# A change to a kernel

A Trainium2 kernel in raw Bass. Each change is traced through the code before it is run; then its result is given, and at the end why.

## The inputs

From the reference program:

~~~python
D_MODEL = 1024
BATCH = 1
SEQ = 512
DEPTH = 1
D_MIX = D_MODEL
M_HEADS = 4
M_HEAD_DIM = 128
D_MLSTM = M_HEADS * M_HEAD_DIM
D_GMLP = D_MIX - D_MLSTM
G_GROUPS = 4
G_DIM = D_GMLP // G_GROUPS
CHUNK = 128
CONV_K = 4
N_EXPERTS = 32
TOP_K = 4
D_FF = D_MODEL
SWIGLU_LIMIT = 7.0
SWIGLU_ALPHA = 1.702
MOE_BLOCK = 128
EPS = 1e-6
PROJ_SIZES = (D_MLSTM, D_MLSTM, D_MLSTM, D_MLSTM, M_HEADS, M_HEADS, D_GMLP, D_GMLP)
D_PROJ = sum(PROJ_SIZES)
kernel_name = "hybrid_mlstm_gmlp_moe"
_drawn_inputs = setup_inputs
def setup_inputs(seed: int = 0) -> dict:
    key = jax.random.key(seed)
    ks = jax.random.split(key, 24)
    nrm = lambda k, shape, s: jax.random.normal(k, shape, jnp.float32) * s
    L = DEPTH
    return {
        "x": nrm(ks[0], (BATCH, SEQ, D_MODEL), 1.0),
        "norm1_gain": 1.0 + nrm(ks[1], (L, D_MODEL), 0.05),
        "w_in": nrm(ks[2], (L, D_MODEL, D_PROJ), D_MODEL ** -0.5),
        "conv_qk": nrm(ks[3], (L, CONV_K, 2 * D_MLSTM), CONV_K ** -0.5),
        "b_igate": nrm(ks[4], (L, M_HEADS), 0.1),
        "b_fgate": jnp.linspace(3.0, 6.0, M_HEADS, dtype=jnp.float32)[None] + nrm(ks[5], (L, M_HEADS), 0.1),
        "mlstm_norm_gain": 1.0 + nrm(ks[6], (L, M_HEADS, M_HEAD_DIM), 0.05),
        "gmlp_ln_gain": 1.0 + nrm(ks[7], (L, D_GMLP), 0.05),
        "w_spatial": nrm(ks[8], (L, G_GROUPS, CHUNK, CHUNK), CHUNK ** -0.5),
        "b_spatial": 1.0 + nrm(ks[9], (L, G_GROUPS, CHUNK), 0.1),
        "gmlp_out_gain": 1.0 + nrm(ks[10], (L, D_GMLP), 0.05),
        "w_out": nrm(ks[11], (L, D_MIX, D_MODEL), D_MIX ** -0.5),
        "norm2_gain": 1.0 + nrm(ks[12], (L, D_MODEL), 0.05),
        "w_router": nrm(ks[13], (L, D_MODEL, N_EXPERTS), D_MODEL ** -0.5),
        "b_router": nrm(ks[14], (L, N_EXPERTS), 0.01),
        "w_up": nrm(ks[15], (L, N_EXPERTS, D_MODEL, 2 * D_FF), D_MODEL ** -0.5),
        "b_up": nrm(ks[16], (L, N_EXPERTS, 2 * D_FF), 0.02),
        "w_down": nrm(ks[17], (L, N_EXPERTS, D_FF, D_MODEL), D_FF ** -0.5),
        "b_down": nrm(ks[18], (L, N_EXPERTS, D_MODEL), 0.02),
        "final_gain": 1.0 + nrm(ks[19], (D_MODEL,), 0.05),
    }
def setup_inputs(seed=0):
    import zlib
    import numpy as np
    out = dict(_drawn_inputs(seed))
    spreads = {}
    factors = {'b_igate': 64.0, 'b_up': 6.246, 'b_down': 7.218}
    for name, (base, spread) in spreads.items():
        noise = np.random.default_rng([zlib.crc32(name.encode()), seed]).standard_normal(out[name].shape)
        drawn = base * np.exp(spread * noise) if base else spread * noise
        out[name] = __import__('jax').numpy.asarray(drawn.astype(out[name].dtype))
    for name, factor in factors.items():
        out[name] = (out[name] * factor).astype(out[name].dtype)
    return out
~~~

## The kernel

This version passes the check below. Parts that the changes do not touch are left out, as marked.

~~~python
import concourse.bass as bass
from concourse import mybir
from contextlib import ExitStack
f32 = mybir.dt.float32
f16 = mybir.dt.float16
i32 = mybir.dt.int32
u32 = mybir.dt.uint32
ALU = mybir.AluOpType
ACT = mybir.ActivationFunctionType
AXX = mybir.AxisListType.X
P = 128
T = 512
D = 1024
NT = T // P
NK = D // P
H = 4
HD = 128
DH = H * HD
NE = 32
TOPK = 4
BT = 32
# ... lines 22 to 29 left out
def hybrid_layer(nc, x, norm1_gain, w_in, conv_qk, b_igate, b_fgate, mlstm_norm_gain, gmlp_ln_gain,
# ... lines 31 to 33 left out
    with ctx:
        def sb(name, shape, dt=f32):
            return ctx.enter_context(nc.sbuf_tensor(name, shape, dt))
        def sem(name):
            return ctx.enter_context(nc.semaphore(name))
        def sems(name, n):
            return [sem(f"{name}{i}") for i in range(n)]
# ... lines 41 to 46 stand in the diff
        PIECE = 4096
        def up(par):
            return W[par][:, 0:2 * UPH].rearrange("p (k g h c) -> p k g h c", k=NK, g=2, h=2)
        def down(par):
            return W[par][:, 2 * UPH:3 * UPH].rearrange("p (k n) -> p k n", k=NK)
        ident = sb("ident", [P, P])
        n2g = sb("n2g", [P, NK])
# ... lines 54 to 75 left out
        vaug = m(NT * H * 129).rearrange("p (c h d) -> p c h d", c=NT, h=H)
        wspT = m(DH)
        lng = m(DH)
        tri, maskneg = m(P), m(P)
        rowsT = m(60)
        bg = m(8)
        gf = m(32).rearrange("p (c n) -> p c n", c=NT)
        gtmp = m(16).rearrange("p (c h) -> p c h", c=NT)
        lf = m(16)
        rtok = m(16)
        tq = m(64).rearrange("p (q c h) -> p q c h", q=4, c=NT)
        st = m(64)
        R = W[1]
        xnT = R[:, 0:4096].rearrange("p (k t) -> p k t", k=NK)
        HT = R[:, 0:2048].rearrange("p (b k t) -> p b k t", b=2, k=NK)
        HS = R[:, 2048:4096].rearrange("p (b n) -> p b n", b=2)
        qkpre = R[:, 4096:8216].rearrange("p (f t) -> p f t", f=8)
        WT = R[:, 4096:6144].rearrange("p (c n) -> p c n", c=NT)
        kw = R[:, 6144:7680].rearrange("p (c n) -> p c n", c=3)
        logits = misc[:, 1024:1152].rearrange("p (c n) -> p c n", c=NT)
        qkT = R[:, 8216:12312].rearrange("p (f t) -> p f t", f=8)
        osig = R[:, 12312:14360].rearrange("p (c n) -> p c n", c=NT)
        sigtmp = R[:, 12312:13336].rearrange("p (b n) -> p b n", b=2)
        ug = R[:, 14360:16408].rearrange("p (c n) -> p c n", c=NT)
        vg = R[:, 16408:18456].rearrange("p (c n) -> p c n", c=NT)
        G = R[:, 18456:24576]
        xin = G[:, 0:4096].rearrange("p (c n) -> p c n", c=NT)
# ... lines 103 to 107 left out
        AT = G[:, 0:1024].rearrange("p (b n) -> p b n", b=2)
# ... lines 109 to 111 left out
        negM = G[0:H, 4620:5132].rearrange("p (c t) -> p c t", c=NT)
        wr = R[:, 15384:15640].rearrange("p (k n) -> p k n", k=NK)
        rb = R[:, 15640:15672]
        wg = R[:, 13336:13592].rearrange("p (k n) -> p k n", k=NK)
# ... lines 116 to 122 stand in the diff
        S = W[0][:, 2 * UPH:3 * UPH]
        xres = S[:, 0:4096].rearrange("p (c n) -> p c n", c=NT)
        hcat = S[:, 4096:8192].rearrange("p (c n) -> p c n", c=NT)
        vsqj = G[:, 2056:2568]
# ... lines 127 to 132 stand in the diff
        off[0] = 8216
        def r(n):
            off[0] += n
            return R[:, off[0] - n:off[0]]
# ... lines 137 to 147 left out
        G16 = r(768).bitcast(f16).rearrange("p (a g) -> p a g", a=16)
# ... lines 149 to 155 stand in the diff
        tokm = r(16)
        part_i = r(4).bitcast(i32)
# ... lines 158 to 164 stand in the diff
        bbs = r(36)
        expb = r(128)
        late = r(4)
        before, heavier, turnb, turn = r(36), r(32), r(32), r(4)
# ... lines 169 to 173 left out
        iota16 = r(48).bitcast(f16)
        lo16, hi16 = r(8).bitcast(f16), r(8).bitcast(f16)
        tok_s, gate_s = r(48).bitcast(f16)[0:BT, :], r(96)[0:BT, :]
        spread16 = r(64).bitcast(f16)[0:BT, :].rearrange("p (j t) -> p j t", j=H)
        spread = r(128)[0:BT, :].rearrange("p (j t) -> p j t", j=H)
# ... lines 179 to 186 left out
        B = [ctx.enter_context(nc.psum_tensor(f"B{i}", [P, 512], f32)) for i in range(8)]
        s_tile = sems("s_tile", NT)
        s_place, s_atp, s_order = sem("s_place"), sem("s_atp"), sem("s_order")
        s_gb, s_gtab, s_small_tab, s_spread, s_g32 = (sem("s_gb"), sem("s_gtab"), sem("s_small_tab"), sem("s_spread"),
                                                      sem("s_g32"))
# ... lines 192 to 200 stand in the diff
        s_proj, s_pev = sem("s_proj"), sem("s_pev")
        s_conv, s_sig, s_qk = sem("s_conv"), sem("s_sig"), sem("s_qk")
        s_vnm, s_vsq, s_vh = sem("s_vnm"), sem("s_vsq"), sem("s_vh")
        s_wspT, s_wspe, s_wspm = sem("s_wspT"), sem("s_wspe"), sem("s_wspm")
        s_sp, s_hg, s_hsq, s_hgr = sem("s_sp"), sem("s_hg"), sem("s_hsq"), sem("s_hgr")
        s_nm, s_s, s_k = sem("s_nm"), sem("s_s"), sem("s_k")
        s_at, s_e, s_wt, s_kw = sem("s_at"), sem("s_e"), sem("s_wt"), sem("s_kw")
        s_p, s_nd = sem("s_p"), sem("s_nd")
# ... lines 209 to 211 left out
        s_nT, s_nTe, s_lg, s_lge = sem("s_nT"), sem("s_nTe"), sem("s_lg"), sem("s_lge")
        s_rowst = sems("s_rowst", 2)
        s_trash = sem("s_trash")
        s_rc, s_v8, s_ex = sem("s_rc"), sem("s_v8"), sem("s_ex")
# ... lines 216 to 233 left out
        s_xr, s_vr, s_hsr, s_lr, s_hr = sem("s_xr"), sem("s_vr"), sem("s_hsr"), sem("s_lr"), sem("s_hr")
# ... lines 235 to 237 left out
            def link(ins):
                n[0] += 1
                ins.then_inc(ch[name], 1)
                eng.wait_ge(ch[name], n[0])
            return link
        def wcols(c0):
            return w_in[0, :, c0:c0 + 512].rearrange("(k p) n -> p k n", p=P)
# ... lines 245 to 252 left out
        def load_bias_up(eng, par, e):
            src = b_up[0, e].rearrange("e (a j c) -> (e j) a c", j=H, c=128)
            eng.dma_start(bias_up[par][0:P:BT, :].rearrange("p (a c) -> p a c", c=128), src).then_inc(s_bu[par], 16)
        def load_bias_dn(eng, par, e):
            src = b_down[0, e].rearrange("e (j c) -> (e j) c", j=H)
            eng.dma_start(bias_dn[par][0:P:BT, :], src).then_inc(s_bd[par], 16)
        block = ctx.enter_context(nc.Block())
        @block.sync
        def _(sp):
            def load_x(c):
                sp.dma_start(xin[:, c, :], x[0, P * c:P * (c + 1), :]).then_inc(s_tile[c], 16)
# ... lines 264 to 278 stand in the diff
                         yzero.unsqueeze(1).broadcast_to([P, T * TOPK * H * 2 // P, 128])).then_inc(s_yclear, 16)
            sp.wait_ge(s_proj, 24)
# ... lines 281 to 356 left out
        def _(pool):
# ... lines 358 to 360 left out
            pool.affine_select(out=ident[:], in_=ident[:], compare_op=ALU.not_equal, fill=1.0, base=0,
                               pattern=[[-1, P]], channel_multiplier=1).then_inc(s_const, 1)
            pool.memset(wg, 0.0).then_inc(s_const, 1)
            pool.memset(yzero, 0.0).then_inc(s_const, 1)
            link(pool.memset(tri, 1.0))
            pool.affine_select(out=tri, in_=tri, compare_op=ALU.is_ge, fill=0.0, base=0,
                               pattern=[[1, P]], channel_multiplier=-1).then_inc(s_const, 1)
# ... lines 368 to 376 stand in the diff
            for c in range(NT):
                pool.wait_ge(s_xsq, c + 1)
                rstd(st[:, c:c + 1], D, s_xr)
            pool.wait_ge(s_wspe, 1)
            pool.affine_select(out=wspT.rearrange("p (g t) -> p g t", g=H), in_=wspT.rearrange("p (g t) -> p g t", g=H),
                               compare_op=ALU.is_ge, fill=0.0, base=0,
                               pattern=[[0, H], [1, P]], channel_multiplier=-1).then_inc(s_wspm, 1)
# ... lines 384 to 399 left out
            pool.iota(iota_i, pattern=[[1, NBMAX]], base=0, channel_multiplier=0).then_inc(s_rc, 1)
            pool.iota(tokm_i, pattern=[[TOPK * P, NT], [1, TOPK]], base=-TOPK * T, channel_multiplier=TOPK)\
                .then_inc(s_rc, 1)
            pool.iota(part_i[:, 0:1], pattern=[[0, 1]], base=0, channel_multiplier=1).then_inc(s_rc, 1)
            pool.memset(ones, 1.0).then_inc(s_rc, 1)
            pool.memset(ones16, 1.0).then_inc(s_rc, 1)
            pool.memset(zrow, 0.0).then_inc(s_rc, 1)
            link(pool.memset(stri, 1.0))
# ... lines 408 to 417 stand in the diff
                rstd(st[:, 40 + c:41 + c], D, s_hr)
# ... lines 419 to 481 left out
        def _(act):
            link = chained(act, "act")
            rows = rows_src
            for r0, n, src in ((0, 8, norm1_gain[0].rearrange("(k p) -> k p", p=P)), (8, 4, mlstm_norm_gain[0]),
# ... lines 486 to 492 stand in the diff
                               accum_out=st[:, c:c + 1]).then_inc(s_xsq, 1)
# ... lines 494 to 531 stand in the diff
            squares = [None]
            def squares_vg(c):
                act.wait_ge(s_vnm, c + 1)
                after_squares()
                act.activation(vsqj, vg[:, c, :], ACT.Square, bias=st[:, 12 + c:13 + c],
                               accum_out=st[:, 16 + c:17 + c]).then_inc(s_vsq, 1)
                squares[0] = (s_vsq, c + 1)
            def squares_gating(c):
                act.wait_ge(s_hg, c + 1)
                after_squares()
                act.activation(vsqj, hcat[:, c, DH:D], ACT.Square, accum_out=st[:, 20 + c:21 + c]).then_inc(s_hsq, 1)
# ... lines 543 to 591 left out
            with act.Fori(0, total) as g:
                act.wait_ge(m_gl, g + 1)
                act.activation(sg, z[:, 0:256], ACT.Sigmoid, scale=ALPHA).then_inc(m_sg, 1)
            for c in range(NT):
# ... lines 596 to 598 left out
                act.activation(sqf, hfin[:, c, :], ACT.Square, accum_out=st_f[:, c:c + 1]).then_inc(f_sq, 1)
        @block.vector
        def _(dve):
            link = chained(dve, "dve")
# ... lines 603 to 618 stand in the diff
                    V.tensor_tensor(xnT[:, 4 * hf:4 * hf + 4, P * c:P * (c + 1)],
                                    B[6 + hf][:].rearrange("p (k t) -> p k t", k=4),
# ... lines 621 to 639 stand in the diff
                        ins = V.tensor_scalar(qkT[:, f, :], qkpre[:, f, 0:T], w, None, ALU.mult)
                    else:
                        ins = V.scalar_tensor_tensor(qkT[:, f, :], qkpre[:, f, j:j + T], w, qkT[:, f, :],
                                                     ALU.mult, ALU.add)
                    if j < 3:
                        link(ins)
                ins.then_inc(s_conv, 1)
            def silu(f):
# ... lines 648 to 655 stand in the diff
                V.memset(Q, 0.0)
                dve.wait_ge(s_rbT, 1)
                V.tensor_copy(bT, B[4][0:H, :].rearrange("p (c t) -> p c t", c=NT))
                link(V.tensor_copy(cm[0][:, :, 64:192], rT))
                a, d = 0, 1
                while d < P:
# ... lines 662 to 667 stand in the diff
                mpb = mp[:, 0:NT].unsqueeze(2).broadcast_to([H, NT, P])
                Mlb = Ml[:, :].unsqueeze(2).broadcast_to([H, NT, P])
                link(V.tensor_tensor(negM, cm[a][:, :, 64:192], mpb, ALU.max))
                link(V.tensor_scalar(negM, negM, -1.0, None, ALU.mult))
                Qq = [Q[32 * q:32 * q + H, :].rearrange("p (c t) -> p c t", c=NT) for q in range(4)]
                V.tensor_tensor(Qq[0], negM, mpb, ALU.add)
# ... lines 674 to 697 stand in the diff
                link(V.tensor_scalar(vg[:, c, :], vg[:, c, :], st[:, 12 + c:13 + c], st[:, 16 + c:17 + c],
                                     ALU.add, ALU.mult))
# ... lines 700 to 706 stand in the diff
                ins.then_inc(s_hg, 1)
            def gating_norm(c):
                dve.wait_ge(s_hsr, c + 1)
# ... lines 710 to 720 stand in the diff
                dve.wait_ge(s_e, c + 1)
                dve.wait_ge(s_s, c + 1)
                V.tensor_tensor(WT[:, c, :], AT[:, c % 2, :], B[3][:], ALU.mult).then_inc(s_wt, 1)
            def numerators(c):
                if c >= 1:
# ... lines 726 to 732 stand in the diff
                    else:
# ... lines 734 to 737 left out
                        V.tensor_tensor(ND[:, h, :], ND[:, h, :], b[:, 0:129], ALU.add).then_inc(s_nd, 1)
                dve.wait_ge(s_nd, H * (c + 1))
# ... lines 740 to 784 left out
            def norm_evac(c):
                for hf in range(2):
                    dve.wait_ge(s_nT, 2 * c + hf + 1)
                    V.tensor_tensor(hnT[:, c % 2, 4 * hf:4 * hf + 4, :], B[4 + hf][:].rearrange("p (k t) -> p k t", k=4),
# ... lines 789 to 799 stand in the diff
                link(V.max_index(i8[:, c, :], v8[:, c, :], logits[:, c, :]))
                link(V.tensor_copy(idxf[:, c, :], i8[:, c, 0:TOPK]))
                link(V.tensor_tensor(OH[:, c], iota_f[:, 0:NE].unsqueeze(1).broadcast_to([P, TOPK, NE]),
                                     idxf[:, c, :].unsqueeze(2).broadcast_to([P, TOPK, NE]), ALU.is_equal))
                link(V.tensor_reduce(Mk[:, c, :], OH[:, c].rearrange("p k e -> p e k"), AXX, ALU.add))
                V.tensor_copy(Mk16[:, c, :], Mk[:, c, :]).then_inc(s_mk, 1)
# ... lines 806 to 824 left out
            for step, c in ((heads, 0), (vg_mean, 0), (heads_gate, 0), (heads, 1), (heads_gate, 1), (vg_norm, 0),
                            (heads, 2), (vg_mean, 1), (heads_gate, 2), (heads, 3), (vg_norm, 1), (heads_gate, 3),
                            (vg_mean, 2), (gating, 0), (vg_norm, 2), (gating, 1), (gating_norm, 0), (vg_mean, 3),
# ... lines 828 to 840 stand in the diff
                    for j in range(H):
                        q = slice(BT * j, BT * (j + 1))
# ... lines 843 to 850 left out
                if c == NT - 1:
# ... lines 852 to 873 stand in the diff
            dve.wait_ge(s_cnt, 2)
            link(V.scalar_tensor_tensor(rk[:, 3:4], ranks[:, 3:4, 0], 1.0, Mk[:, 3:4, 0], ALU.add, ALU.mult))
            V.tensor_scalar(pick[0][:, 3, :], lanes, rk[:, 3:4], st[:, 43:44], ALU.is_equal, ALU.mult).then_inc(s_pick, 1)
# ... lines 877 to 881 left out
            V.tensor_scalar(nbb[0:NE, P:P + NE], ones[0:NE, 0:NE], late[0:NE, 0:1], None, ALU.mult).then_inc(s_ranked, 1)
# ... lines 883 to 1030 left out
            def add_residual(c):
                dve.wait_ge(s_tile[c], 32)
# ... lines 1033 to 1036 left out
                    .then_inc(f_y, 1)
# ... lines 1038 to 1044 stand in the diff
                final_norm(c)
        @block.tensor
        def _(pe):
# ... lines 1048 to 1054 stand in the diff
                ins.then_inc(s_proj, 1)
# ... lines 1056 to 1065 stand in the diff
                    for k in range(4):
                        ins = nc.tensor.transpose(B[6 + hf][:, P * k:P * (k + 1)],
# ... lines 1068 to 1095 stand in the diff
                    for c in range(NT):
                        mm(B[5][0:H, P * c:P * (c + 1)], rtok[:, H * c:H * (c + 1)], ident[:], start=True, stop=True)
                        ins = mm(B[4][0:H, P * c:P * (c + 1)], lf[:, H * c:H * (c + 1)], tri, start=True, stop=True)
                    ins.then_inc(s_rbT, 1)
                if f == 6:
                    pe.wait_ge(s_q, 1)
                    picks = ident[:].rearrange("p (q n) -> p q n", q=4)[:, :, 0:H]
# ... lines 1103 to 1109 stand in the diff
            def spatial(c):
                pe.wait_ge(s_vh, c + 1)
                pe.wait_ge(*((s_hg, c) if c >= 1 else (s_wspm, 1)))
                for g in range(H):
                    ins = mm(B[7][:, P * g:P * (g + 1)], wspT[:, P * g:P * (g + 1)], vg[:, c, P * g:P * (g + 1)],
                             start=True, stop=True)
# ... lines 1116 to 1126 stand in the diff
                    ins = mm(B[3][:, P * h:P * (h + 1)], qkT[:, H + h, t], qkT[:, h, t], start=True, stop=True)
                ins.then_inc(s_s, 1)
                if c < NT - 1:
                    pe.wait_ge(*((s_kw, H * c) if c >= 1 else (s_wspe, 1)))
# ... lines 1131 to 1133 left out
            def chunk_heads(c):
                pe.wait_ge(s_wt, c + 1)
                if c < NT - 1:
# ... lines 1137 to 1145 stand in the diff
                    if c < NT - 1:
# ... lines 1147 to 1152 stand in the diff
                    pe.wait_ge(s_hTe, 2 * c)
# ... lines 1154 to 1158 left out
            def rank_of(c):
                for d in range(c + 1):
                    ins = mm(B[2][:, NE * c:NE * (c + 1)], stri16 if d == c else ones16, Mk16[:, d, :],
# ... lines 1162 to 1168 stand in the diff
                ins.then_inc(s_cnt, 1)
            def project_out(c):
                pe.wait_ge(s_hTe, 2 * c + 2)
                for n in range(2):
# ... lines 1173 to 1178 stand in the diff
                            ranks_early()
# ... lines 1180 to 1188 stand in the diff
                    pe.wait_ge(s_n2row, 64)
                for hf in range(2):
                    pe.wait_ge(s_h, 2 * c + hf + 1)
                    for k in range(4):
# ... lines 1193 to 1205 stand in the diff
                    pe.wait_ge(s_qk, 8)
                chunk_products(c)
            for c in range(NT):
# ... lines 1209 to 1216 left out
                elif c == 2:
# ... lines 1218 to 1228 stand in the diff
                    for j in range(H):
                        ins = mm(B[3][BT * j:BT * (j + 1), QC * n:QC * (n + 1)]
# ... lines 1231 to 1360 left out
~~~

## The check

Each version is built for the chip and then run in the instruction-level simulator with its race detector on. The run must end, and the outputs must be finite and agree with the reference within bounds. A version can fail by a data race, a semaphore race, a deadlock, NaN or inf, wrong values, a read of memory that it has not written, or a refusal by the build. The simulator fills memory that was never written with NaN and refuses most reads of bytes that still belong to an earlier tile.

## Change 1, to the kernel above

~~~diff
--- before.py
+++ after.py
@@ -41,6 +41,7 @@
         hres = nc.dram_tensor("hres", (NROW, QC), f32, kind="Internal").ap()
         hsrow = nc.dram_tensor("hsrow", (NROW, QC), f32, kind="Internal").ap()
         yrow = nc.dram_tensor("yrow", (YROW, QC), f32, kind="Internal").ap()
+        nmrow = nc.dram_tensor("nmrow", (H, T), f32, kind="Internal").ap()
         WSZ = 24576
         W = [sb("W0", [P, WSZ]), sb("W1", [P, WSZ])]
         UPH = NK * 2 * 512
@@ -116,7 +117,7 @@
         gpart = R[:, 16408:16920]
         fold4 = G[:, 5424:5432]
         yzero = G[:, 5480:5608]
-        sel = G[0:H, 5608:6120].rearrange("p (h t) -> p h t", h=H)
+        NM = G[:, 2568:4616].rearrange("p (h c t) -> p h c t", h=H, c=NT)
         grp = [W[0][:, 4096 * i:4096 * (i + 1)].rearrange("p (k n) -> p k n", k=NK) for i in range(6)]
         VG, VGG, QG, KG, UG, OG = range(6)
         wo = W[0][:, UPH:2 * UPH].rearrange("p (k n) -> p k n", k=NK)
@@ -127,6 +128,7 @@
         sq1k = misc[:, 0:1024]
         wsp_src = ug[:, 0, :].rearrange("p (g s) -> p g s", g=H)
         rows_src = ug[0:60, 1, 0:P]
+        rspread = ug[:, 2, :]
         yfin = W[0][:, 0:16384].rearrange("p (c n) -> p c n", c=NT)
         hfin = W[0][:, 16384:20480].rearrange("p (c n) -> p c n", c=NT)
         grow, sqf, st_f = W[0][:, 20480:21504], W[0][:, 21504:22528], W[0][:, 22528:22532]
@@ -149,7 +151,7 @@
         Ug = r(512).rearrange("p (a t) -> p a t", a=16)
         hnT = R[:, tabs0:tabs0 + 2048].rearrange("p (b k t) -> p b k t", b=2, k=NK)
         Mk = r(128).rearrange("p (c e) -> p c e", c=NT)
-        pos = r(128).rearrange("p (c e) -> p c e", c=NT)
+        strips, fold32 = r(128), r(NE)
         iota_i = r(96).bitcast(i32)
         iota_f = r(96)
         tokm_i = r(16).bitcast(i32)
@@ -158,7 +160,6 @@
         partf = r(4)
         ones = r(128)
         stri = r(128)
-        tre = r(36)
         cnt = r(8)
         cnt_i = cnt.bitcast(i32)
         nbb = r(128 + NE)
@@ -192,9 +193,9 @@
         s_rows, s_wg, s_small, s_late = sem("s_rows"), sem("s_wg"), sem("s_small"), sem("s_late")
         s_grp = sems("s_grp", 6)
         s_wo, s_xres = sem("s_wo"), sem("s_xres")
-        s_const, s_gpart, s_gparte = sem("s_const"), sem("s_gpart"), sem("s_gparte")
-        s_xsq, s_xs, s_xT, s_xTe = sem("s_xsq"), sem("s_xs"), sem("s_xT"), sem("s_xTe")
-        s_rT, s_rTe = sem("s_rT"), sem("s_rTe")
+        s_const, s_strip, s_stripe = sem("s_const"), sem("s_strip"), sem("s_stripe")
+        s_xsq, s_qev, s_xT, s_xTe = sem("s_xsq"), sem("s_qev"), sem("s_xT"), sem("s_xTe")
+        s_rT, s_vg2 = sem("s_rT"), sem("s_vg2")
         s_gates, s_gneg, s_gln, s_lf = sem("s_gates"), sem("s_gneg"), sem("s_gln"), sem("s_lf")
         s_btok, s_rtok, s_rbT, s_q, s_tq, s_tqe = (sem("s_btok"), sem("s_rtok"), sem("s_rbT"), sem("s_q"),
                                                   sem("s_tq"), sem("s_tqe"))
@@ -264,15 +265,20 @@
             def load_group(slot, c0):
                 sp.dma_start(grp[slot], wcols(c0)).then_inc(s_grp[slot], 16)
             load_x(0)
-            load_x(1)
-            load_group(VG, 1024)
-            load_x(2)
-            load_x(3)
+            sp.dma_start(grp[VG][:, 0:4, :], wcols(1024)[:, 0:4, :]).then_inc(s_grp[VG], 16)
+            sp.dma_start(grp[VG][:, 4:8, :], wcols(1024)[:, 4:8, :]).then_inc(s_vg2, 16)
+            for c in range(1, NT):
+                load_x(c)
             load_group(QG, 0)
-            sp.wait_ge(s_const, 6)
+            sp.wait_ge(s_const, 5)
             sp.dma_start(wg[:, :, 0:8], w_in[0, :, 2048:2056].rearrange("(k p) n -> p k n", p=P)).then_inc(s_wg, 16)
             for slot, c0 in ((KG, 512), (OG, 1536), (VGG, 2568), (UG, 2056)):
                 load_group(slot, c0)
+            sp.wait_ge(s_q, 1)
+            sp.dma_start(nmrow.rearrange("h (c t) -> h c t", c=NT), negM).then_inc(s_nm, 16)
+            sp.wait_ge(s_nm, 16)
+            sp.dma_start(NM.rearrange("p h c t -> p (h c t)"),
+                         nmrow.rearrange("(a h) t -> a (h t)", a=1).broadcast_to([P, H * T])).then_inc(s_nm, 16)
             sp.wait_ge(s_proj, 12)
             sp.dma_start(wo, w_out[0].rearrange("(k p) n -> p k n", p=P)).then_inc(s_wo, 16)
             sp.dma_start(yrow[0:T * TOPK * H, :].rearrange("(p r) (a n) -> p (r a) n", p=P, n=128),
@@ -368,9 +374,6 @@
             link(pool.memset(maskneg, 0.0))
             pool.affine_select(out=maskneg, in_=maskneg, compare_op=ALU.is_ge, fill=-BIG, base=0,
                                pattern=[[1, P]], channel_multiplier=-1).then_inc(s_const, 1)
-            link(pool.memset(sel, 0.0))
-            pool.affine_select(out=sel, in_=sel, compare_op=ALU.not_equal, fill=1.0, base=0,
-                               pattern=[[-1, H], [0, P]], channel_multiplier=1).then_inc(s_const, 1)
             def rstd(col, n, done):
                 link(pool.tensor_scalar(col, col, 1.0 / n, EPS, ALU.mult, ALU.add))
                 pool.tensor_tensor(col, col, half[:, 0:col.shape[1]], ALU.pow).then_inc(done, 1)
@@ -408,10 +411,7 @@
             link(pool.affine_select(out=stri, in_=stri, compare_op=ALU.is_gt, fill=0.0, base=0,
                                     pattern=[[1, P]], channel_multiplier=-1))
             pool.tensor_copy(stri16, stri).then_inc(s_rc, 1)
-            link(pool.memset(tre, 1.0))
-            pool.affine_select(out=tre, in_=tre, compare_op=ALU.is_gt, fill=0.0, base=0,
-                               pattern=[[1, 36]], channel_multiplier=-1).then_inc(s_rc, 1)
-            pool.wait_ge(s_rc, 8)
+            pool.wait_ge(s_rc, 7)
             pool.dma_start(hsrow[T * H:NROW, :], zrow).then_inc(s_trash, 16)
             for c in range(NT):
                 pool.wait_ge(s_h2, c + 1)
@@ -486,7 +486,7 @@
                                (12, 4, gmlp_out_gain[0].rearrange("(k p) -> k p", p=P)),
                                (16, 8, norm2_gain[0].rearrange("(k p) -> k p", p=P)),
                                (24, 32, conv_qk[0].rearrange("j (f p) -> (j f) p", p=P)), (56, 4, b_spatial[0])):
-                act.dma_start(rows[r0:r0 + n, :], src).then_inc(s_rows, 16)
+                act.dma_start(rows[r0:r0 + n, :], src).then_inc(s_rows if r0 == 0 else s_small, 16)
             for c in range(NT):
                 act.wait_ge(s_tile[c], 16)
                 act.activation(qkT[:, 2 * c:2 * c + 2, :], xin[:, c, :].rearrange("p (a n) -> p a n", a=2), ACT.Square,
@@ -494,38 +494,31 @@
             act.dma_start(bg[:, 0:4], b_igate.broadcast_to([P, H])).then_inc(s_gb, 16)
             act.dma_start(bg[:, 4:8], b_fgate.broadcast_to([P, H])).then_inc(s_gb, 16)
             act.dma_start(lng, gmlp_ln_gain.broadcast_to([P, DH])).then_inc(s_small, 16)
-            act.dma_start(wsp_src, w_spatial[0].rearrange("g t s -> t g s")).then_inc(s_late, 16)
+            act.dma_start(wsp_src, w_spatial[0].rearrange("g t s -> t g s")).then_inc(s_small, 16)
             for c in range(NT):
                 act.wait_ge(s_proj, 1 + c)
-                act.activation(vaug[:, c, :, 0:HD], B[c % 2][:].rearrange("p (h d) -> p h d", h=H), ACT.Copy)\
-                    .then_inc(s_pev, 1)
-            for n in range(8):
-                act.wait_ge(s_proj, n + 5)
-                act.activation(qkpre[:, n, 3:515], B[n % 2][:], ACT.Copy).then_inc(s_pev, 1)
-                if n == 0:
-                    act.wait_ge(s_gneg, 1)
-                    link(act.activation(gtmp, gtmp, ACT.Exp))
-                    act.activation(gtmp, gtmp, ACT.Ln, bias=1.0).then_inc(s_gln, 1)
-                if n >= 1:
-                    f = n - 1
-                    act.wait_ge(s_conv, f + 1)
-                    if f >= 2:
-                        act.wait_ge(s_qk, f - 1)
-                    act.activation(sigtmp[:, f % 2, :], qkT[:, f, :], ACT.Sigmoid).then_inc(s_sig, 1)
-            act.wait_ge(s_conv, 8)
-            act.wait_ge(s_qk, 6)
-            act.activation(sigtmp[:, 1, :], qkT[:, 7, :], ACT.Sigmoid).then_inc(s_sig, 1)
+                act.wait_ge(s_xr, c + 1)
+                act.activation(vaug[:, c, :, 0:HD], B[c % 2][:].rearrange("p (h d) -> p h d", h=H), ACT.Copy,
+                               scale=st[:, c:c + 1]).then_inc(s_pev, 1)
+            act.wait_ge(s_gneg, 1)
+            link(act.activation(gtmp, gtmp, ACT.Exp))
+            act.activation(gtmp, gtmp, ACT.Ln, bias=1.0).then_inc(s_gln, 1)
+            for f in range(8):
+                act.wait_ge(s_conv, f + 1)
+                if f >= 2:
+                    act.wait_ge(s_qk, f - 1)
+                act.activation(sigtmp[:, f % 2, :], qkT[:, f, :], ACT.Sigmoid).then_inc(s_sig, 1)
             act.wait_ge(s_qk, 8)
             def sigmoid_o(c):
                 act.wait_ge(s_proj, 13 + c)
-                act.activation(osig[:, c, :], B[c % 2][:], ACT.Sigmoid).then_inc(s_pev, 1)
+                act.activation(osig[:, c, :], B[c % 2][:], ACT.Sigmoid, scale=st[:, c:c + 1]).then_inc(s_pev, 1)
             def gelu_vg(c):
                 act.wait_ge(s_proj, 17 + 2 * c)
-                act.activation(vg[:, c, :], B[0][:], ACT.Gelu_apprx_tanh, accum_out=st[:, 8 + c:9 + c])\
-                    .then_inc(s_pev, 1)
+                act.activation(vg[:, c, :], B[0][:], ACT.Gelu_apprx_tanh, scale=st[:, c:c + 1],
+                               accum_out=st[:, 8 + c:9 + c]).then_inc(s_pev, 1)
             def gelu_u(c):
                 act.wait_ge(s_proj, 18 + 2 * c)
-                act.activation(ug[:, c, :], B[1][:], ACT.Gelu_apprx_tanh).then_inc(s_pev, 1)
+                act.activation(ug[:, c, :], B[1][:], ACT.Gelu_apprx_tanh, scale=st[:, c:c + 1]).then_inc(s_pev, 1)
             def after_squares():
                 if squares[0]:
                     act.wait_ge(*squares[0])
@@ -603,16 +596,9 @@
             V = nc.vector
             V.memset(qkpre[:, :, 0:3], 0.0)
             link(V.memset(vaug[:, :, :, HD:HD + 1], 1.0))
-            def x_norm(c):
-                dve.wait_ge(s_xr, c + 1)
-                V.tensor_scalar(xin[:, c, :], xin[:, c, :], st[:, c:c + 1], None, ALU.mult).then_inc(s_xs, 1)
-            for c in range(NT):
-                x_norm(c)
-                if c == 0:
-                    dve.wait_ge(s_rT, 1)
-                    V.tensor_copy(rowsT, B[5][:, 0:60]).then_inc(s_rTe, 1)
-                    dve.wait_ge(s_rTe, 1)
-                    V.tensor_copy(n2g[:], rowsT[:, 16:24])
+            dve.wait_ge(s_rT, 1)
+            link(V.tensor_copy(rowsT[:, 0:8], B[5][:, 0:8]))
+            for c in range(NT):
                 for hf in range(2):
                     i = 2 * c + hf
                     dve.wait_ge(s_xT, i + 1)
@@ -621,19 +607,29 @@
                                     rowsT[:, 4 * hf:4 * hf + 4].unsqueeze(2).broadcast_to([P, 4, P]), ALU.mult)\
                         .then_inc(s_xTe, 1)
             V.tensor_reduce(fold4, ident[:].rearrange("p (a n) -> p n a", a=4)[:, 0:8, :], AXX, ALU.add)
-            dve.wait_ge(s_gpart, 1)
-            V.tensor_copy(gpart, B[4][:]).then_inc(s_gparte, 1)
+            dve.wait_ge(s_strip, 1)
+            V.tensor_copy(gpart, B[4][:]).then_inc(s_stripe, 1)
+            dve.wait_ge(s_rT, 2)
+            link(V.tensor_copy(rowsT[:, 8:60], B[5][:, 72:124]))
+            V.tensor_copy(n2g[:], rowsT[:, 16:24])
+            dve.wait_ge(s_rT, 3)
+            link(V.tensor_copy(rspread, B[2][:]))
             dve.wait_ge(s_gates, 1)
             dve.wait_ge(s_gb, 32)
-            link(V.tensor_tensor(gf, B[5][:, 0:32].rearrange("p (c n) -> p c n", c=NT),
-                                 bg.unsqueeze(1).broadcast_to([P, NT, 8]), ALU.add))
+            dve.wait_ge(s_xr, NT)
+            for c in range(NT):
+                link(V.scalar_tensor_tensor(gf[:, c, :], B[5][:, 8 * c:8 * (c + 1)], st[:, c:c + 1], bg,
+                                            ALU.mult, ALU.add))
             link(V.tensor_scalar(gtmp, gf[:, :, 4:8], -1.0, None, ALU.mult))
             V.tensor_tensor(gtmp, gtmp, gf[:, :, 4:8], ALU.min).then_inc(s_gneg, 1)
             dve.wait_ge(s_gln, 1)
             V.scalar_tensor_tensor(lf.rearrange("p (c h) -> p c h", c=NT), gf[:, :, 4:8], 0.0, gtmp,
                                    ALU.min, ALU.subtract).then_inc(s_lf, 1)
+            def qk_out(f):
+                dve.wait_ge(s_proj, f + 5)
+                V.tensor_tensor(qkpre[:, f, 3:515], B[f % 2][:], rspread, ALU.mult).then_inc(s_qev, 1)
             def conv(f):
-                dve.wait_ge(s_pev, f + 5)
+                dve.wait_ge(s_qev, f + 1)
                 for j in range(4):
                     w = rowsT[:, 24 + 8 * j + f:25 + 8 * j + f]
                     if j == 0:
@@ -648,8 +644,8 @@
                 dve.wait_ge(s_sig, f + 1)
                 V.scalar_tensor_tensor(qkT[:, f, :], qkT[:, f, :], 1.0 if f < 4 else HD ** -0.5,
                                        sigtmp[:, f % 2, :], ALU.mult, ALU.mult).then_inc(s_qk, 1)
-            def gates_rows():
-                rT = B[5][0:H, :].rearrange("p (c t) -> p c t", c=NT)
+            rT = B[5][0:H, :].rearrange("p (c t) -> p c t", c=NT)
+            def gates_scan():
                 V.memset(cm[0][:, :, 0:64], -BIG)
                 V.memset(cm[1][:, :, 0:64], -BIG)
                 V.memset(mp[:, 0:1], 0.0)
@@ -662,6 +658,8 @@
                     link(V.tensor_tensor(cm[1 - a][:, :, 64:192], cm[a][:, :, 64:192], cm[a][:, :, 64 - d:192 - d],
                                          ALU.max))
                     a, d = 1 - a, 2 * d
+                return a
+            def gates_rows(a):
                 for c in range(NT):
                     link(V.tensor_tensor(Ml[:, c:c + 1], mp[:, c:c + 1], cm[a][:, c, 191:192], ALU.max))
                     link(V.tensor_tensor(mp[:, c + 1:c + 2], Ml[:, c:c + 1], bT[:, c, P - 1:P], ALU.add))
@@ -674,24 +672,40 @@
                 V.tensor_tensor(Qq[1], rT, Mlb, ALU.subtract)
                 V.tensor_tensor(Qq[2], mpb, Mlb, ALU.subtract)
                 V.tensor_tensor(Qq[3], negM, bT, ALU.subtract).then_inc(s_q, 1)
-            for f in range(8):
-                if f == 2:
-                    dve.wait_ge(s_btok, 1)
-                    V.tensor_tensor(rtok.rearrange("p (c h) -> p c h", c=NT), gf[:, :, 0:4],
-                                    B[5][:, 0:16].rearrange("p (c h) -> p c h", c=NT), ALU.subtract)\
-                        .then_inc(s_rtok, 1)
-                if f == 3:
-                    gates_rows()
-                if f == 7:
-                    dve.wait_ge(s_wspT, 1)
-                    V.tensor_copy(wspT, B[4][:]).then_inc(s_wspe, 1)
-                conv(f)
-                if f >= 1:
-                    silu(f - 1)
+            qk_out(0)
+            conv(0)
+            qk_out(1)
+            conv(1)
+            silu(0)
+            dve.wait_ge(s_btok, 1)
+            V.tensor_tensor(rtok.rearrange("p (c h) -> p c h", c=NT), gf[:, :, 0:4],
+                            B[5][:, 0:16].rearrange("p (c h) -> p c h", c=NT), ALU.subtract).then_inc(s_rtok, 1)
+            qk_out(2)
+            conv(2)
+            silu(1)
+            scanned = gates_scan()
+            qk_out(3)
+            gates_rows(scanned)
+            qk_out(4)
+            conv(3)
+            silu(2)
+            conv(4)
+            silu(3)
+            qk_out(5)
+            conv(5)
+            silu(4)
+            qk_out(6)
+            conv(6)
+            silu(5)
+            dve.wait_ge(s_wspT, 1)
+            V.tensor_copy(wspT, B[4][:]).then_inc(s_wspe, 1)
+            qk_out(7)
+            conv(7)
+            silu(6)
             silu(7)
-            dve.wait_ge(s_small, 16)
+            dve.wait_ge(s_small, 112)
             def vg_mean(c):
-                dve.wait_ge(s_pev, 17 + 2 * c)
+                dve.wait_ge(s_pev, 9 + 2 * c)
                 V.tensor_scalar(st[:, 12 + c:13 + c], st[:, 8 + c:9 + c], -1.0 / DH, None, ALU.mult).then_inc(s_vnm, 1)
             def vg_norm(c):
                 dve.wait_ge(s_vr, c + 1)
@@ -700,7 +714,7 @@
                 V.tensor_tensor(vg[:, c, :], vg[:, c, :], lng, ALU.mult).then_inc(s_vh, 1)
             def gating(c):
                 dve.wait_ge(s_sp, c + 1)
-                dve.wait_ge(s_pev, 18 + 2 * c)
+                dve.wait_ge(s_pev, 10 + 2 * c)
                 for g in range(H):
                     ins = V.scalar_tensor_tensor(hcat[:, c, DH + P * g:DH + P * (g + 1)], B[7][:, P * g:P * (g + 1)],
                                                  rowsT[:, 56 + g:57 + g], ug[:, c, P * g:P * (g + 1)], ALU.add, ALU.mult)
@@ -710,11 +724,12 @@
                 V.tensor_scalar(hcat[:, c, DH:D], hcat[:, c, DH:D], st[:, 20 + c:21 + c], None, ALU.mult)\
                     .then_inc(s_hgr, 1)
             def exponents(c):
-                dve.wait_ge(s_nm, c + 1)
+                if c == 0:
+                    dve.wait_ge(s_nm, 32)
                 if c >= 2:
                     dve.wait_ge(s_wt, c - 1)
                 for h in range(H):
-                    ins = V.scalar_tensor_tensor(AT[:, c % 2, P * h:P * (h + 1)], B[2][:, P * h:P * (h + 1)],
+                    ins = V.scalar_tensor_tensor(AT[:, c % 2, P * h:P * (h + 1)], NM[:, h, c, :],
                                                  rtok[:, H * c + h:H * c + h + 1], maskneg, ALU.add, ALU.add)
                 ins.then_inc(s_at, 1)
             def weights(c):
@@ -726,7 +741,7 @@
                     dve.wait_ge(s_hm, c)
                 for h in range(H):
                     dve.wait_ge(s_p, H * c + h + 1)
-                    b = B[5 + h % 2]
+                    b = B[(5, 6, 2, 4)[h]]
                     if c == 0:
                         V.tensor_copy(Cst[:, h, :], b[:, 258:387])
                         V.tensor_copy(ND[:, h, :], b[:, 0:129]).then_inc(s_nd, 1)
@@ -789,11 +804,13 @@
                                     n2g[:, 4 * hf:4 * hf + 4].unsqueeze(2).broadcast_to([P, 4, P]), ALU.mult)\
                         .then_inc(s_nTe, 1)
             def top_experts(c):
+                dve.wait_ge(s_strip, c + 2)
+                V.tensor_copy(strips, B[6][:, 0:P]).then_inc(s_stripe, 1)
                 dve.wait_ge(s_lg, c + 1)
                 if c == 0:
                     dve.wait_ge(s_n2row, 64)
                 dve.wait_ge(s_hr, c + 1)
-                V.scalar_tensor_tensor(logits[:, c, :], B[6][:, 0:NE], st[:, 40 + c:41 + c], rb, ALU.mult, ALU.add)\
+                V.scalar_tensor_tensor(logits[:, c, :], B[7][:, 0:NE], st[:, 40 + c:41 + c], rb, ALU.mult, ALU.add)\
                     .then_inc(s_lge, 1)
                 dve.wait_ge(s_lge, c + 1)
                 link(V.max(v8[:, c, :], logits[:, c, :]))
@@ -828,13 +845,32 @@
                             (gating, 2), (vg_norm, 3), (gating_norm, 1), (cat_evac, 0), (gating, 3),
                             (gating_norm, 2), (gating_norm, 3)):
                 step(c)
-            for c in range(NT):
+            def routing_constants():
+                dve.wait_ge(s_rc, 7)
+                V.tensor_copy(iota_f, iota_i)
+                V.tensor_copy(iota16, iota_i)
+                V.tensor_copy(tokm, tokm_i)
+                V.tensor_copy(spread16, ident[0:BT, 0:BT].unsqueeze(1).broadcast_to([BT, H, BT]))
+                V.tensor_copy(spread, ident[0:BT, 0:BT].unsqueeze(1).broadcast_to([BT, H, BT]))
+                V.tensor_scalar(part_i[:, 1:2], part_i[:, 0:1], 5, None, ALU.logical_shift_right)
+                link(V.tensor_scalar(part_i[:, 2:3], part_i[:, 0:1], 31, None, ALU.bitwise_and))
+                link(V.tensor_copy(partf[:, 1:3], part_i[:, 1:3]))
+                link(V.tensor_scalar(partf[:, 3:4], partf[:, 1:2], float(T * TOPK * H), None, ALU.add))
+                V.tensor_scalar(partf[:, 2:3], partf[:, 2:3], float(H), None, ALU.mult)
+                link(V.tensor_copy(partf[:, 0:1], part_i[:, 0:1]))
+                link(V.tensor_scalar(late[:, 1:2], partf[:, 0:1], -2.0, 0.0, ALU.add, ALU.min))
+                V.scalar_tensor_tensor(late[:, 1:2], late[:, 1:2], -4096.0, partf[:, 0:1], ALU.mult, ALU.subtract)
+                link(V.tensor_scalar(expb, ones, partf[:, 0:1], None, ALU.mult))
+                V.tensor_reduce(fold32, ident[:].rearrange("p (a n) -> p n a", a=4), AXX, ALU.add)
+            for c in range(NT):
+                if c >= 1:
+                    norm_evac(c - 1)
+                    top_experts(c - 1)
                 residual(c, 0)
                 if c + 1 < NT:
                     cat_evac(c + 1)
-                if c >= 1:
-                    norm_evac(c - 1)
-                    top_experts(c - 1)
+                if c == 0:
+                    routing_constants()
                 if c == 1:
                     second_gain(0, 0)
                     second_gain(0, 1)
@@ -852,22 +888,6 @@
                     norm_evac(c)
                 if c >= 1:
                     second_gain(c, 1)
-                if c == 0:
-                    dve.wait_ge(s_rc, 8)
-                    V.tensor_copy(iota_f, iota_i)
-                    V.tensor_copy(iota16, iota_i)
-                    V.tensor_copy(tokm, tokm_i)
-                    V.tensor_copy(spread16, ident[0:BT, 0:BT].unsqueeze(1).broadcast_to([BT, H, BT]))
-                    V.tensor_copy(spread, ident[0:BT, 0:BT].unsqueeze(1).broadcast_to([BT, H, BT]))
-                    V.tensor_scalar(part_i[:, 1:2], part_i[:, 0:1], 5, None, ALU.logical_shift_right)
-                    link(V.tensor_scalar(part_i[:, 2:3], part_i[:, 0:1], 31, None, ALU.bitwise_and))
-                    link(V.tensor_copy(partf[:, 1:3], part_i[:, 1:3]))
-                    link(V.tensor_scalar(partf[:, 3:4], partf[:, 1:2], float(T * TOPK * H), None, ALU.add))
-                    V.tensor_scalar(partf[:, 2:3], partf[:, 2:3], float(H), None, ALU.mult)
-                    link(V.tensor_copy(partf[:, 0:1], part_i[:, 0:1]))
-                    link(V.tensor_scalar(late[:, 1:2], partf[:, 0:1], -2.0, 0.0, ALU.add, ALU.min))
-                    V.scalar_tensor_tensor(late[:, 1:2], late[:, 1:2], -4096.0, partf[:, 0:1], ALU.mult, ALU.subtract)
-                    link(V.tensor_scalar(expb, ones, partf[:, 0:1], None, ALU.mult))
             top_experts(NT - 1)
             V.tensor_tensor(gate, v8[:, :, 0:TOPK], v8[:, :, 0:1].broadcast_to([P, NT, TOPK]), ALU.subtract)\
                 .then_inc(s_v8, 1)
@@ -1038,7 +1058,7 @@
             for c in range(NT):
                 sums(c)
             add_residual(0)
-            dve.wait_ge(s_late, 32)
+            dve.wait_ge(s_late, 16)
             for c in range(NT):
                 if c + 1 < NT:
                     add_residual(c + 1)
@@ -1048,7 +1068,11 @@
             mm = nc.tensor.matmul
             def project(n, lhs, rhs, slot):
                 pe.wait_ge(s_grp[slot], 16)
-                if n >= 2:
+                if n >= 14:
+                    pe.wait_ge(s_pev, n - 9)
+                elif n >= 6:
+                    pe.wait_ge(s_qev, n - 5)
+                else:
                     pe.wait_ge(s_pev, n - 1)
                 for k in range(NK):
                     ins = mm(B[n % 2][:], lhs(k), rhs(k), start=(k == 0), stop=(k == NK - 1))
@@ -1056,10 +1080,10 @@
             def tokens(n, c, slot):
                 project(n, lambda k: xnT[:, k, P * c:P * (c + 1)], lambda k: grp[slot][:, k, :], slot)
             pe.wait_ge(s_const, 1)
-            pe.wait_ge(s_rows, 96)
-            nc.tensor.transpose(B[5][:, 0:60], rows_src, ident[0:60, 0:60]).then_inc(s_rT, 1)
+            pe.wait_ge(s_rows, 16)
+            nc.tensor.transpose(B[5][:, 0:8], rows_src[0:8, :], ident[0:8, 0:8]).then_inc(s_rT, 1)
             def turn_x(c):
-                pe.wait_ge(s_xs, c + 1)
+                pe.wait_ge(s_tile[c], 16)
                 for hf in range(2):
                     if c >= 1:
                         pe.wait_ge(s_xTe, 2 * c + hf - 1)
@@ -1068,28 +1092,39 @@
                                                   xin[:, c, P * (4 * hf + k):P * (4 * hf + k + 1)], ident[:])
                     ins.then_inc(s_xT, 1)
             turn_x(0)
-            turn_x(1)
-            for c in range(NT):
-                pe.wait_ge(s_xTe, 2 * c + 2)
-                tokens(c, c, VG)
-                if c + 2 < NT:
-                    turn_x(c + 2)
+            for c in range(NT):
+                if c >= 2:
+                    pe.wait_ge(s_pev, c - 1)
+                for k in range(NK):
+                    if k % 4 == 0:
+                        pe.wait_ge(s_xTe, 2 * c + k // 4 + 1)
+                        pe.wait_ge((s_grp[VG], s_vg2)[k // 4], 16)
+                    if k == 6 and c + 1 < NT:
+                        turn_x(c + 1)
+                    ins = mm(B[c % 2][:], xnT[:, k, P * c:P * (c + 1)], grp[VG][:, k, :], start=(k == 0), stop=(k == NK - 1))
+                ins.then_inc(s_proj, 1)
             pe.wait_ge(s_wg, 16)
             for k in range(NK):
                 a = k % 4
                 ins = mm(B[4][BT * a:BT * (a + 1), :], wg[:, k, :], xnT[:, k, :], start=(k < 4), stop=(k >= 4))
-            ins.then_inc(s_gpart, 1)
+            ins.then_inc(s_strip, 1)
+            pe.wait_ge(s_small, 112)
+            nc.tensor.transpose(B[5][:, 64:124], rows_src, ident[0:60, 0:60]).then_inc(s_rT, 1)
+            pe.wait_ge(s_xr, NT)
+            for c in range(NT):
+                ins = mm(B[2][:, P * c:P * (c + 1)], st[:, c:c + 1].broadcast_to([P, P]), ident[:], start=True, stop=True)
+            ins.then_inc(s_rT, 1)
             for f in range(8):
                 slot, col = (QG, KG)[f // 4], 128 * (f % 4)
                 project(4 + f, lambda k: grp[slot][:, k, col:col + 128], lambda k: xnT[:, k, :], slot)
                 if f == 0:
-                    pe.wait_ge(s_gparte, 1)
+                    pe.wait_ge(s_stripe, 1)
                     for c in range(NT):
                         ins = mm(B[5][:, 8 * c:8 * (c + 1)], gpart[:, P * c:P * (c + 1)], fold4, start=True, stop=True)
                     ins.then_inc(s_gates, 1)
                 if f == 1:
                     pe.wait_ge(s_lf, 1)
-                    pe.wait_ge(s_const, 6)
+                    pe.wait_ge(s_const, 5)
                     mm(B[5][:, 0:16], tri, lf, start=True, stop=True).then_inc(s_btok, 1)
                 if f == 2:
                     pe.wait_ge(s_rtok, 1)
@@ -1103,7 +1138,6 @@
                     for c in range(NT):
                         ins = mm(B[5][:, 16 * c:16 * (c + 1)], Q[:, P * c:P * (c + 1)], picks, start=True, stop=True)
                     ins.then_inc(s_tq, 1)
-                    pe.wait_ge(s_late, 16)
                     for g in range(H):
                         ins = nc.tensor.transpose(B[4][:, P * g:P * (g + 1)], wsp_src[:, g, :], ident[:])
                     ins.then_inc(s_wspT, 1)
@@ -1116,11 +1150,6 @@
                 ins.then_inc(s_sp, 1)
             def chunk_products(c):
                 t = slice(P * c, P * (c + 1))
-                if c >= 1:
-                    pe.wait_ge(s_at, c)
-                for h in range(H):
-                    ins = mm(B[2][:, P * h:P * (h + 1)], sel[:, h, :], negM[:, c, :], start=True, stop=True)
-                ins.then_inc(s_nm, 1)
                 if c >= 1:
                     pe.wait_ge(s_wt, c)
                 for h in range(H):
@@ -1137,9 +1166,11 @@
                     pe.wait_ge(s_kw, H * (c + 1))
                 for h in range(H):
                     i = H * c + h
-                    if i >= 2:
-                        pe.wait_ge(s_nd, i - 1)
-                    b = B[5 + h % 2]
+                    if i >= 4:
+                        pe.wait_ge(s_nd, i - 3)
+                    if i == 3:
+                        pe.wait_ge(s_kw, H * (NT - 1))
+                    b = B[(5, 6, 2, 4)[h]]
                     ins = mm(b[:, 0:129], WT[:, c, P * h:P * (h + 1)], vaug[:, c, h, :], start=True, stop=True)
                     if c >= 1:
                         ins = mm(b[:, 129:258], qkT[:, h, P * c:P * (c + 1)], Cst[:, h, :], start=True, stop=True)
@@ -1147,6 +1178,8 @@
                         ins = mm(b[:, 258:387], kw[:, c, HD * h:HD * (h + 1)], vaug[:, c, h, :], start=True, stop=True)
                     ins.then_inc(s_p, 1)
             def cat(c):
+                if c == 0:
+                    pe.wait_ge(s_nd, NT * H)
                 pe.wait_ge(s_hm, c + 1)
                 pe.wait_ge(s_hgr, c + 1)
                 if c >= 1:
@@ -1162,7 +1195,7 @@
                              start=(d == 0), stop=(d == c))
                 return ins
             def ranks_early():
-                pe.wait_ge(s_rc, 8)
+                pe.wait_ge(s_rc, 7)
                 pe.wait_ge(s_mk, NT - 1)
                 for c in range(NT - 1):
                     ins = rank_of(c)
@@ -1173,6 +1206,13 @@
                     if c >= 1:
                         pe.wait_ge(s_h, 2 * (c - 1) + n + 1)
                     for k in range(NK):
+                        if n == 0 and c >= 1:
+                            if k == 2:
+                                router_turn(c - 1)
+                            if k == 5:
+                                router_strips(c - 1)
+                            if k == 7:
+                                router_fold(c - 1)
                         ins = mm(B[n][:], HT[:, c % 2, k, :], wo[:, k, 512 * n:512 * (n + 1)],
                                  start=(k == 0), stop=(k == NK - 1))
                         if c == NT - 1 and n == 1 and k == 4:
@@ -1180,9 +1220,7 @@
                     ins.then_inc(s_out, 1)
                     if n == 0 and c + 1 < NT:
                         cat(c + 1)
-                    if n == 0 and c >= 1:
-                        router(c - 1)
-            def router(c):
+            def router_turn(c):
                 if c >= 1:
                     pe.wait_ge(s_nTe, 2 * c)
                 else:
@@ -1193,13 +1231,20 @@
                         ins = nc.tensor.transpose(B[4 + hf][:, P * k:P * (k + 1)],
                                                   xres[:, c, P * (4 * hf + k):P * (4 * hf + k + 1)], ident[:])
                     ins.then_inc(s_nT, 1)
-                if c >= 1:
-                    pe.wait_ge(s_lge, c)
+            def router_strips(c):
                 for k in range(NK):
                     if k % 4 == 0:
                         pe.wait_ge(s_nTe, 2 * c + k // 4 + 1)
-                    ins = mm(B[6][:, 0:NE], hnT[:, c % 2, k, :], wr[:, k, :], start=(k == 0), stop=(k == NK - 1))
-                ins.then_inc(s_lg, 1)
+                    a = k % 4
+                    ins = mm(B[6][BT * a:BT * (a + 1), 0:P], wr[:, k, :], hnT[:, c % 2, k, :], start=(k < 4), stop=(k >= 4))
+                ins.then_inc(s_strip, 1)
+            def router_fold(c):
+                if c >= 1:
+                    pe.wait_ge(s_lge, c)
+                else:
+                    pe.wait_ge(s_hg, NT)
+                pe.wait_ge(s_stripe, c + 2)
+                mm(B[7][:, 0:NE], strips, fold32, start=True, stop=True).then_inc(s_lg, 1)
             for c in range(NT):
                 tokens(12 + c, c, OG)
                 if c == 0:
@@ -1218,11 +1263,13 @@
                     spatial(1)
             cat(0)
             spatial(3)
-            pe.wait_ge(s_pev, 24)
+            pe.wait_ge(s_pev, 16)
             pe.wait_ge(s_wo, 16)
             for c in range(NT):
                 project_out(c)
-            router(NT - 1)
+            router_turn(NT - 1)
+            router_strips(NT - 1)
+            router_fold(NT - 1)
             def pick_rows(n, tiles):
                 for c in tiles:
                     quarters = xres[:, c, :].rearrange("p (m j i r) -> p j m r i", m=4, j=H, r=2)
~~~

### Trace

**Step 1, hunks in order.**
- DRAM `nmrow` is added. `sel` goes and `NM` = G[2568:4616] comes. `rspread` = ug[:,2,:].
- `pos` becomes `strips, fold32`; `tre` goes.
- Semaphores: `s_gpart/s_gparte` become `s_strip/s_stripe`. `s_xs` and `s_rTe` go; `s_qev` and `s_vg2` are new.
- SP: VG is loaded in halves, s_const target 5, negM goes to DRAM and back as a broadcast.
- Pool: `sel` and `tre` are removed, s_rc target 7.
- ACT: row loads split over s_rows and s_small, evacuations scaled by st, no q/k evacuation.
- DVE: no x_norm, rowsT in two parts, q/k evacuation times rspread, gates in two functions, exponents from NM, heads on banks (5,6,2,4), router strips, constants moved.
- PE: project waits, interleaved turn_x, second rows transpose, spread into B[2], router split in three.

**Step 2, DMA counts.** There are six row loads: one gives s_rows 16, five give s_small 80. lng and wsp add 32, making 112, which both PE and DVE await. s_late loses wsp, so 32 becomes 16. s_vg2 has one DMA. s_nm gets 16, SP waits 16, the second DMA brings 32, and DVE waits 32. No partial sum of two in-flight DMAs is used.

**Step 3, s_const and s_rc.** ident, wg, yzero, tri, maskneg make 5. Three iotas, ones, ones16, zrow, stri16 make 7. Both targets match.

**Step 4, first PE loop.** At c=0, k=0 waits xTe 1 and k=4 waits xTe 2. At k=6 turn_x(1) waits s_tile[1], then xTe 1 and 2 for B[6] and B[7]. DVE supplies these after s_rT 1, which needs only s_rows 16 and s_const 1. At c=3 no turn follows. B[c%2] at c=2 waits pev 1. ACT gives pev c+1 after s_xr c+1, from squares issued earlier and Pool's rstd. The transposes inside an open group use other banks, so they clear no bits of it.

**Step 5, projection waits.** pev now counts v 1–4, o 5–8, and vg/u 9–16. n=4 and 5 await pev 3 and 4 (users n=2, 3). n=6 awaits qev 1 (user n=4). n=12 awaits qev 7 (n=10) and n=13 awaits qev 8. n=14 awaits pev 5 (n=12), and n=23 awaits pev 14 (n=21, 21-7=14). `vg_mean` awaits 9+2c and gating 10+2c, and the end awaits 16. All agree. Any s_pev wait in heads_gate lies in left-out lines.

**Step 6, scaling.** Row scaling by rstd commutes with the projection, so v, o, vg and u take `scale=st[:, c:c + 1]`. Gates take st times B[5] plus bg. For q and k, the product of st broadcast as lhsT with ident is out[m,n]=st[n], the token factor along the free axis. `link(V.tensor_copy(rspread, B[2][:]))` precedes its reads. qk_out(f) reads B[f%2], which is n=4+f. Its one PSUM input and one SBUF input are legal.

**Step 7, rspread storage.** ug[:,0] holds wsp and ug[:,1] holds rows, so ug[:,2] is disjoint. It starts at 15384, where wr lies, but wr is already inside the old ug. gelu_u comes after ACT's `act.wait_ge(s_qk, 8)`, hence after qk_out(7).

**Step 8, q/k order on three engines.** DVE runs out0, conv0, out1, conv1, silu0, then waits btok. PE at f=1 needs s_lf, and ACT has done Exp and Ln before any sigmoid. rtok lets PE produce rbT at f=2, with project(6) needing qev 1 and project(7) qev 2, both already given. gates_scan, out3 (proj 8) and gates_rows give s_q. PE f=6 needs qev 5 and s_q, then emits wspT. DVE has out6 before its s_wspT wait, and project(11) needs qev 6. sigmoid(f) awaits conv f+1 and qk f-1, and silus run 0 to 7. No cycle.

**Step 9, NM.** It overlaps the end of xin (to 4096) and possibly cm and bT, whose lines are left out. SP's DMA waits s_q, raised on `V.tensor_tensor(Qq[3], negM, bT, ALU.subtract)`, the last reader of bT; cm's reader is linked earlier. xin's readers finished before xTe and s_xr. vsqj ends at 2568 and negM starts at 4620. The two DMAs have a full-count wait between them, which the Trainium skill's DMA page requires of a dependent DMA. The layout h,(c t) matches `NM[:, h, c, :]`.

**Step 10, bank 5 in the gates phase.** PE writes B[5][:,64:124] and raises s_rT 2. DVE reads 72:124 after raising s_stripe 1. PE writes B[5][:,0:32] after `pe.wait_ge(s_stripe, 1)`. Is DVE's read ordered before that write? No semaphore does it: s_stripe precedes the read, and project(4) waits only s_grp[QG] 16 and pev 3. The bytes are disjoint, yet the bank is one, and the Trainium skill's PSUM page says disjoint columns still collide if accessed together. In time, PE runs four spread matmuls and eight 512-column matmuls between s_rT 2 and the gates write, while DVE has a 52-column copy left. DVE needs at most the gpart copy first, which began at s_strip. The accesses should lie microseconds apart. A real overlap is unlikely; a detector that orders whole banks by semaphores alone would object. The next write to columns 72:124 (rbT) follows s_rtok, so the bytes themselves are ordered.

**Step 11, heads.** Bank i is reused at i+4 and waits `s_nd, i - 3`: i=4 awaits 1, i=15 awaits 12. B[2]'s last reader (rspread) precedes s_qk 8. B[4] appears to carry the k transposes; i=3 awaits s_kw 12. All chunk_products precede the heads in the printed loop; the producer of s_kw is left out. cat(0) awaits nd 16, and DVE's heads(3) stands before cat_evac(0).

**Step 12, router.** PE in project_out(1): k=2 router_turn(0) awaits s_h 1 and 2, from DVE iteration 0. k=5 strips await nTe 1 and 2; DVE iteration 1 starts with norm_evac(0). s_strip becomes 2, DVE copies and raises s_stripe 2, and the fold at k=7 awaits it and s_hg 4, so B[7] is free. DVE then awaits s_lg before residual(1,0), which needs the s_out that follows. At c=3, ranks_early awaits s_mk 3 and top_experts(2) is at the head of that iteration. The last router(3) follows project_out(3). Each strip starts at k<4 and stops at k+4 in its own quadrant, so `first_mm` does not clear another's bits. fold32[p,n] sums ident over four blocks, selecting p mod 32. It is written in iteration 0, before the strips copy that PE awaits. B[6] is rewritten only after the previous fold awaited s_stripe; strips only after s_lg.

**Step 13, removed names.** No printed line still reads pos, tre, sel or s_xs; left-out uses cannot be judged. The r() area grows 32 then shrinks 36.

**Step 14, weighing.** Counts, values and ordering close. The one open point is the B[5] read against the gates write: disjoint bytes, bank-only, and far apart in time. The riskiest new buffer, NM, is closed by `sp.wait_ge(s_q, 1)` and `dve.wait_ge(s_nm, 32)`. The forecast is a pass, with a data race as the main alternative.

Verdict before the run: it passes the check (chance of passing: 66 in 100).

### Result

The version failed with a data race.

~~~text
PsumBankConflict: PSUM bank conflict (core 0): PE WRITE(B5) and the earlier DVE READ(B5) both use PSUM bank 5, partitions 0-31, and nothing orders them: the earlier instruction is DVE instruction #14 and engine PE is only synchronized with DVE instructions through #13.
Prior Instruction I-929 : DVE TensorCopy wait:S[s_rT]>=2 out=[dt.float32@misc_set+3352:[[3624, 128], [1, 52]]] in=[dt.float32@B5_set+72:[[512, 128], [1, 52]]]  update:S[chain_dve]++1
Current Instruction I-2200 :  PE Matmult wait:S[s_stripe]>=1 out=[dt.float32@B5_set:[[512, 128], [1, 8]]] in=[dt.float32@W1_set+23880:[[24576, 128], [1, 8]], dt.float32@W1_set+16408:[[24576, 128], [1, 128]]] start_tensor_calc=True stop_tensor_calc=True tile_size=(128, 128) tile_position=(0, 0) 
~~~

## Trying a fix

Step 10 found it: DVE #14 is the 52-column read of B5 behind `s_rT` 2, while PE's gates matmul waits only for `s_stripe` 1, raised by #13, the `gpart` copy. A repair can make `s_stripe` cover that read; swapping the two copies needs no new semaphore.

~~~diff
--- before.py
+++ after.py
@@ -608,9 +608,9 @@
                         .then_inc(s_xTe, 1)
             V.tensor_reduce(fold4, ident[:].rearrange("p (a n) -> p n a", a=4)[:, 0:8, :], AXX, ALU.add)
-            dve.wait_ge(s_strip, 1)
-            V.tensor_copy(gpart, B[4][:]).then_inc(s_stripe, 1)
             dve.wait_ge(s_rT, 2)
             link(V.tensor_copy(rowsT[:, 8:60], B[5][:, 72:124]))
             V.tensor_copy(n2g[:], rowsT[:, 16:24])
+            dve.wait_ge(s_strip, 1)
+            V.tensor_copy(gpart, B[4][:]).then_inc(s_stripe, 1)
             dve.wait_ge(s_rT, 3)
             link(V.tensor_copy(rspread, B[2][:]))
~~~

The linked `rowsT` copy has completed before the `gpart` copy raises `s_stripe`, so the gates write to B5 follows it. PE raises `s_strip` 1 and `s_rT` 2 without awaiting `s_stripe`, so the swap adds no cycle, and no count or space total changes. The printed bank handovers of the heads and router are ordered. The remaining risk is a second fault that the first hid, likely around left-out readers of B2, B4 or NM's bytes. Chance of passing: 76 in 100.

The patched version passed the check.

The run confirms that with the `rowsT` copy ahead of the `gpart` copy, `s_stripe` 1 covers the B[5] read, and that no second fault shows in the check; the patched version was not run on a chip. It cures the fault and keeps the whole change. It gives up the freedom to copy `gpart` while the five later row loads, `lng` and `wsp_src` are still being awaited through `s_small` 112.

## Why change 1 failed

One engine's write to a PSUM bank and quadrant must be ordered by a semaphore after another engine's read of the same bank and quadrant, and a count covers only what completed up to the instruction that raises it. `project(4, ...)` adds an ACT count, s_pev 3, and nothing about DVE.

In the passing kernel DVE waited for s_rTe, raised by the `rowsT` copy, before the `gpart` copy that raised s_gparte, so that count covered the read.

The Trainium skill's PSUM page makes a TensorE write and a VectorE read meeting in one bank and quadrant a hardware error with wrong data, disjoint columns included. A chip is therefore exposed, though only where the two overlap in time. That is likely rare and was not run.

The trace in hindsight. Step 10 went wrong, and only in its verdict. It found the pair, wrote "No semaphore does it" and recalled that disjoint columns still collide. It then closed the question with "The accesses should lie microseconds apart". That set an estimate of matmul time against a check that asks for an order. Step 14 carried it on as "bank-only, and far apart in time" and forecast a pass.

The printed lines were enough: no DVE increment raised at or after the read is awaited by PE before the gates matmul. The check names a race detector, and the PSUM page says to guard with semaphores by bank × quadrant, not by address. Once the missing order was established, the data race was the forecast.

The recounted waits of steps 2, 3 and 5 hold: s_small 112, s_const 5, s_rc 7, and s_pev 14 for n=23. The trace named no second fault, and the patched version showed none.

To carry over. When a change moves a PSUM read after the increment that used to cover it, check that the next write by another engine to the same bank and quadrant is still ordered after the read: the writer waits, directly or through other engines' waits, for a count raised by the read itself or by a later compute instruction or drain of its engine. Disjoint columns and estimated time gaps do not supply that order.
